# A change to a kernel

A Trainium2 kernel in raw Bass. Each change is traced through the code before it is run; then its result is given, and at the end why.

## The inputs

From the reference program:

~~~python
D_MODEL = 1024
BATCH = 1
SEQ = 256
DEPTH = 2
N_HEADS = 16
HEAD_DIM = D_MODEL // N_HEADS
N_MIXERS = 2
GRID_W = 64
NA_ROWS = 8
NA_COLS = 16
DIL_GROUPS = ((128, 1), (512, 4), (2048, 16))
N_GROUPS = len(DIL_GROUPS)
BAND_BLOCK = 128
D_FF = -(-8 * D_MODEL // (3 * 256)) * 256
RMS_EPS = 1e-6
NEG_INF = -1e30
N_A_LAYERS = (DEPTH + 1) // 2
N_B_LAYERS = DEPTH // 2
D_MIX = D_MODEL
GROUP_W = D_MIX // 4
HEAD_DIM_2 = 64
GLA_HEADS = GROUP_W // HEAD_DIM_2
GLA_GATE_RANK = 16
GLA_GATE_NORMALIZER = 16.0
GLA_CHUNK = 64
FOX_HEADS = GROUP_W // HEAD_DIM_2
FOX_BLOCK = 128
SSM_HEADS = GROUP_W // HEAD_DIM_2
SSM_HEAD_DIM = HEAD_DIM_2
SSM_GROUPS = 2
SSM_STATE = 128
SSM_CONV = 4
SSM_CHUNK = 128
SSM_XBC = GROUP_W + 2 * SSM_GROUPS * SSM_STATE
SC_GROUPS = 4
SC_CONV = 3
D_FF_2 = 2816
EPS = 1e-6
GLA_COLS = 4 * GROUP_W + GLA_GATE_RANK
FOX_COLS = 3 * GROUP_W + FOX_HEADS
SSM_COLS = GROUP_W + SSM_XBC + SSM_HEADS
SC_COLS = 3 * GROUP_W
_drawn_inputs = setup_inputs
def setup_inputs(seed=0):
    out = dict(first_inputs(seed))
    for name, value in second_inputs(seed + 1).items():
        if name != "x":
            out[name + "_2"] = value
    return out
def setup_inputs(seed=0):
    import zlib
    import numpy as np
    out = dict(_drawn_inputs(seed))
    spreads = {}
    factors = {'norm_ffn_post': 2.782,
     'ffn1_norm_2': 8.0,
     'mix_norm_2': 3.292,
     'gla_b_gate_2': 6.726,
     'gla_norm_2': 28.487,
     'fox_b_forget_2': 14.021,
     'fox_q_norm_2': 8.0,
     'fox_k_norm_2': 8.0,
     'fox_out_norm_2': 53.327,
     'ssm_conv_b_2': 19.191,
     'ssm_D_2': 26.72,
     'ssm_norm_2': 54.885,
     'sc_out_norm_2': 57.078,
     'ffn2_norm_2': 8.0}
    for name, (base, spread) in spreads.items():
        noise = np.random.default_rng([zlib.crc32(name.encode()), seed]).standard_normal(out[name].shape)
        drawn = base * np.exp(spread * noise) if base else spread * noise
        out[name] = jnp.asarray(drawn.astype(out[name].dtype))
    for name, factor in factors.items():
        out[name] = (out[name] * factor).astype(out[name].dtype)
    return out
~~~

## The kernel

This version passes the check below. Parts that the changes do not touch are left out, as marked.

~~~python
from contextlib import ExitStack
import numpy as np
from concourse import mybir
F32 = mybir.dt.float32
FR = mybir.dt.float32r
U32 = mybir.dt.uint32
ALU = mybir.AluOpType
ACT = mybir.ActivationFunctionType
AX = mybir.AxisListType
D = 1024
S = 256
FF = 2816
NF = FF // 128
NK = 8
NH = 16
RAW = 3
RING = 4
# ... lines 18 to 98 left out
    def up(self, *names):
        self.n += self.by
        for name in names:
            self.at[name if isinstance(name, tuple) else (name,)] = self.n
        return self.sem, self.by
    def of(self, *name):
        return self.sem, self.at[name] if self.known else 1
class Line:
    def __init__(self, on):
        self.on = on
        self.passed = {}
    def wait_ge(self, sem, n):
        if self.passed.get(sem.name, 0) < n:
            self.passed[sem.name] = n
            self.on.wait_ge(sem, n)
# ... lines 114 to 121 left out
BASE = [0, 16, 49, 89, 122, 155, 174, 207, 240, 259, 292]
TOK_FIRST = (1, 3, 4)
# ... lines 124 to 126 left out
def build(nc, w_all, x_in, w_gu, cst, dist, prm, post, rpb, out):
    ctx = ExitStack()
    with ctx:
        def sb(name, shape, dt=F32, align=32):
            return ctx.enter_context(nc.sbuf_tensor(name, shape, dt, align_bytes=align))
        def signal(name, by=1):
            return Signal(ctx.enter_context(nc.semaphore(name)), by)
        C = sb("C", [128, NCST])
        PR = sb("PR", [128, NPAR])
        gu = sb("gu", [16, 2, 256])
        ss = sb("ss", [128, 16])
        rr_ = sb("rr", [128, 2])
        rp_ = sb("rp", [128, 2])
# ... lines 140 to 147 stand in the diff
        def arena(specs):
            c = ExitStack()
            made = {}
            with c:
                for name, shape, dt in specs:
                    made[name] = c.enter_context(nc.sbuf_tensor(name, shape, dt))
# ... lines 154 to 157 left out
        AN = arena(att_of("n") + [("nV", [128, 2, D], F32), ("nq", [128, 4, 512], F32),
                                  ("nB", [128, NH * 384], F32), ("nrb", [128, 2, S], F32),
                                  ("ngb", [128, D], F32), ("ntm", [128, 2, D], F32), ("noh", [128, NK, S], FR),
                                  ("nol", [128, NK, S], FR), ("nsmA", [128, 4, 8], F32)])
        AD = arena([("doh", [128, NK, S], FR), ("dol", [128, NK, S], FR)] + att_of("d") +
                   [("dV", [128, 3, 2, D], F32), ("dq", [128, 6, 512], F32),
                    ("dD", [128, 2, 512], F32), ("dB", [128, 4, 1024], F32), ("dsmA", [128, 4, 8], F32)])
        AD["dgb"] = AD["dD"][:, :, :].rearrange("p a b -> p (a b)")
# ... lines 166 to 172 stand in the diff
                    ("hg4", [128, 512], F32)] + att_of("h") +
                   [("hxn", [128, 2, D], F32), ("hqk", [128, 2, 512], F32), ("hvz", [128, 2, 512], F32),
                    ("hvg", [128, 2, 512], F32), ("hka", [128, 2, S], F32), ("hcv", [128, 6, S], F32),
                    ("hd", [128, 6, S], F32), ("hy", [128, 2, 768], F32), ("hg1", [128, 512], F32),
                    ("hg2", [128, 512], F32), ("hg5", [128, 512], F32), ("hSS", [128, 3, 256], F32),
# ... lines 178 to 181 left out
        AH.update(arena([("fce", [128, 6, S], FR), ("fqa", [128, 2, S], FR), ("fg3", [128, 2, S], FR),
                         ("fg4", [128, 2, S], FR)]))
        H = AH
        cvf = H["hcv"][:, :, :].rearrange("p a b -> p (a b)")
        Xs, LS = H["hxn"][:, 0, 512:1024], H["hxn"][:, 1, :]
        Xd, Xe, Bt_, ST = cvf[:, 0:512], cvf[:, 512:768], cvf[:, 768:1024], cvf[:, 1024:1280]
        AT = H["hxb"][:, :, :].rearrange("p a b -> p (a b)")[:, 0:1024]
        c2 = H["hqk"][:, 0, :]
        fo = H["hxn"][:, 0, 0:512].rearrange("p (a b) -> p a b", a=2)
        P = [ctx.enter_context(nc.psum_tensor(f"P{i}", [128, 512], F32)) for i in range(8)]
        s_raw = [signal(f"s_raw{i}", 16) for i in range(RAW)]
        s_first = signal("s_first", 16)
        s_x = [[signal(f"s_x{t}{h}", 16) for h in range(2)] for t in range(2)]
        s_ident, s_prm, s_cst, s_gu, s_dist = (signal(n, 16) for n in ("s_ident", "s_prm", "s_cst", "s_gu", "s_dist"))
        s_rpb = [signal(f"s_rpb{i}", 16) for i in range(4)]
        s_post = signal("s_post", 16)
        s_out = [[signal(f"s_out{t}{h}", 16) for h in range(2)] for t in range(2)]
        mm, tx, ta, th = (signal(n) for n in ("pe_proj", "pe_turn", "pe_att", "pe_mix"))
        hi, ax, aa, af, ah = (signal(n) for n in ("act_wh", "act_x", "act_att", "act_ffn", "act_mix"))
        lo, vx, va, vf, vh = (signal(n) for n in ("dve_wl", "dve_x", "dve_att", "dve_ffn", "dve_mix"))
# ... lines 202 to 207 left out
        def grp(ap, n):
            return ap.rearrange("p (a b) -> p a b", a=n)
        def pair(ap, n):
            return ap.rearrange("p t (a b) -> p t a b", a=n)
        def flat(ap):
            return ap.rearrange("p a b -> p (a b)")
# ... lines 214 to 221 left out
        rb2 = rb[:, :].unsqueeze(1).broadcast_to([128, 2, S])
# ... lines 223 to 234 left out
            return ap.rearrange("p (j t) -> p t j", t=2)
        def near(ap):
            return ap.rearrange("p (t j) -> p t j", t=2)
        def tile(ap, t):
# ... lines 239 to 251 stand in the diff
        def sp_program(e):
            q = Line(e)
            def fetch(m):
                if m >= RAW:
                    q.wait_ge(*hi.of(m - RAW))
                    q.wait_ge(*lo.of(m - RAW))
                w = width(m)
                q.on.dma_start(raw[m % RAW][:, 0:w], w_all[m, :, 0:w]).then_inc(*s_raw[m % RAW].up(m))
            def gain_row(s, gb):
                if s:
                    q.wait_ge(*mm.of("half", s - 1, 1, 1))
                    q.wait_ge(*vx.of("lo", s, 1, 7))
                    q.wait_ge(*ax.of("sq", s, 1, 1))
# ... lines 265 to 275 left out
            for m in range(RAW, len(PL)):
# ... lines 277 to 285 left out
                if m == BASE[2] + 5:
                    q.wait_ge(*mm.of("half", 1, 1, 1))
                    q.wait_ge(*vx.of("lo", 2, 1, 7))
                    q.wait_ge(*ax.of("sq", 2, 1, 1))
# ... lines 290 to 304 left out
        def pe_program(e):
            t_ = Line(e)
            held = {}
            def claim(b):
                for sig, *name in held.pop(b, ()):
                    t_.wait_ge(*sig.of(*name))
            def mul(o, l, r, start, stop):
                return t_.on.matmul(o, l, r, start=start, stop=stop, skip_group_check=True)
            def turn(s, t, q):
                b = xbank(s, t, q)
                claim(b)
# ... lines 316 to 319 left out
                held[b] = [(vx, "lo", s, t, 4 * q + 3)]
            def factors(s, b=6):
                claim(b)
                t_.wait_ge(*gx.of("r", s))
                for t in range(2):
                    k = mul(P[b][:, toks(t)], rr_[:, t:t + 1].broadcast_to([128, 128]), ident, True, True)
                k.then_inc(*tx.up(("rb", s)))
                held[b] = [(vx, "rb", s)]
            def feat(s, m, b, c0=0, c1=8, between=None):
                n = 2 if PL[m][0] == "P" else 1
                h4 = wh[m % RING][:, 0:n * 1024].rearrange("p (j c n) -> p j c n", j=n, c=NK)
                l4 = wl[m % RING][:, 0:n * 1024].rearrange("p (j c n) -> p j c n", j=n, c=NK)
                if c0 == 0:
                    claim(b)
                t_.wait_ge(*hi.of(m))
                for j in range(n):
                    o = P[b][:, j * S:(j + 1) * S]
                    for c in range(c0, c1):
                        for t in range(2):
                            t_.wait_ge(*ax.of("hi", s, t, c))
                        mul(o, h4[:, j, c, :], xh[:, c, :], c == 0 and j == 0, False)
                        for t in range(2):
                            t_.wait_ge(*vx.of("lo", s, t, c))
                        mul(o, h4[:, j, c, :], xl[:, c, :], False, False)
                    t_.wait_ge(*lo.of(m))
                    for c in range(c0, c1):
                        k = mul(o, l4[:, j, c, :], xh[:, c, :], False, c == NK - 1)
                    if c1 == 8 and j == n - 1:
# ... lines 348 to 360 stand in the diff
                h3 = wh[m % RING][:, :].rearrange("p (c n) -> p c n", c=step)
                l3 = wl[m % RING][:, :].rearrange("p (c n) -> p c n", c=step)
                if m:
                    t_.wait_ge(*hi.of(m))
                for z in ((0, 1) if perm else (t,)):
                    t_.wait_ge(*ax.of("hi", s, z, c))
                xa, xb = ((tile(x[:, c, :], t) if perm else x[:, c, toks(t)]) for x in (xh, xl))
                for hf, b in enumerate(banks):
                    o = P[b][:, :]
                    if c == 0:
                        claim(b)
                    if m == 0:
                        t_.wait_ge(*hi.of(0, i, hf))
                    mul(o, xa, h3[:, i, halfs(hf)], c == 0, False)
                    t_.wait_ge(*(lo.of(0, i, hf) if m == 0 else lo.of(m)))
                    mul(o, xa, l3[:, i, halfs(hf)], False, False)
                    for z in ((0, 1) if perm else (t,)):
                        t_.wait_ge(*vx.of("lo", s, z, c))
                    k = mul(o, xb, h3[:, i, halfs(hf)], False, c == NK - 1)
                if names:
                    k.then_inc(*mm.up(*names))
            def tok(s, m, k0, banks, between=None, perm=False):
                step = 4 // len(banks[0])
                for i in range(step):
                    for t in range(2):
                        block(s, m, i, k0 + i, t, banks[t], [("piece", m)] if t and i == step - 1 else (), perm)
                    if between is not None and i % 2 and k0 + i < NK - 1:
                        between()
            def values_first(s, banks, start=None):
                m = BASE[s]
                for t in range(2):
                    for p in range(3):
                        for i in range(2):
                            block(s, m + p, i, 2 * p + i, t, banks[t], [("piece", m + p)] if t and i else ())
# ... lines 395 to 402 left out
            def gates_first(s):
# ... lines 404 to 406 left out
                def part(p, t):
                    g, c0 = place[p]
                    for i in range(4):
                        names = [("tok", s, g, t)] if p % 2 and i == 3 else []
                        if t and i == 3:
                            names.append(("piece", m + p))
                        block(s, m + p, i, c0 + i, t, (banks[g][t],), names)
                        if t == 0:
                            border(s, 4 * p + i)
                for t in range(2):
                    for p in range(3):
                        part(p, t)
                for t in range(2):
                    part(3, t)
# ... lines 421 to 427 stand in the diff
                        for j in range(2):
                            k = t_.on.transpose(P[b][:, j * S + t * 128:j * S + t * 128 + 128],
                                                AF["fth"][:, t, toks(2 * z + j)], ident)
                    k.then_inc(*tx.up(("th", s, z)))
                    held[b] = [(vf, "tl", s, z)]
            def half(s, m, order, opnd, ready, banks, split, after):
# ... lines 434 to 436 left out
                def rows(i, ts):
# ... lines 438 to 440 left out
                    t_.wait_ge(*hi.of(n))
                    t_.wait_ge(*ready(c)[0])
                    for t in ts:
                        b = banks[2 * hf + t]
                        o = P[b][:, :]
                        if i == first[hf]:
                            claim(b)
                        mul(o, ah_[:, toks(t)], wh[n % RING][:, halfs(i % 4)], i == first[hf], False)
                        t_.wait_ge(*lo.of(n))
                        mul(o, ah_[:, toks(t)], wl[n % RING][:, halfs(i % 4)], False, False)
                        t_.wait_ge(*ready(c)[1])
                        k = mul(o, al_[:, toks(t)], wh[n % RING][:, halfs(i % 4)], False, i == last[hf])
                        done = [("half", s, hf, t)] if i == last[hf] else []
                        if t == 1 and i % 4 == 3:
                            done.append(("piece", n))
                        if done:
                            k.then_inc(*mm.up(*done))
# ... lines 458 to 465 left out
                    for hf in range(2):
                        held[banks[2 * hf + t]] = [(vx, "free", s, hf, t)]
            def ffn(s):
                m = BASE[s]
                if s in TOK_FIRST:
# ... lines 471 to 481 stand in the diff
                    if s in POST:
                        if t == 1 and i == 41:
                            turn(s + 1, 0, 0)
                        if t == 1 and i == 43:
# ... lines 486 to 492 left out
                half(s, m + NF, DOWN, lambda c: (AF["fhh"][:, c, :], AF["fhl"][:, c, :]),
                     lambda c: (af.of("hh", s, c), vf.of("hl", s, c)), (2, 3, 4, 5), 2 if s in POST else 1, after)
            def scores_na(p):
                t_.wait_ge(*va.of("q", 0, p))
                for h in range(2):
                    claim(2 + h)
                for t in range(2):
                    for h in range(2):
                        q = AN["nq"][64 * h:64 * h + 64, p % 4, :]
                        k = mul(P[2 + h][:, t * S:(t + 1) * S], q[:, toks(t)], q[:, S:2 * S], True, True)
# ... lines 503 to 505 left out
            def probs(s, n, pA, banks, place):
                for h in range(2):
                    b = banks[h]
                    claim(b)
# ... lines 510 to 514 left out
            def values_na(p):
                b = 6 + p % 2
                claim(b)
                t_.wait_ge(*aa.of("V", 0, 3))
                for y in range(2):
                    for h in range(2):
                        t_.wait_ge(*aa.of("c", 0, p, h))
                        k = mul(P[b][64 * h:64 * h + 64, 0:S], AN["nV"][:, y, (2 * p + h) * 64:(2 * p + h) * 64 + 64],
# ... lines 523 to 609 left out
            def dil():
                t_.wait_ge(*s_cst.of(0))
                b0 = BASE[2]
# ... lines 613 to 617 left out
                for z in (1, 2):
                    banks = ((6, 7), (3, 5)) if z == 1 else ((0, 1), (2, 4))
                    for m in range(4):
                        tok(2, b0 + 4 * z + m, 2 * m, banks, None, True)
                        if z == 1 and m == 0:
                            claim(0)
                            t_.wait_ge(*vx.of("rb", 2))
# ... lines 625 to 664 left out
            def hybrid(s):
# ... lines 666 to 808 left out
                def gla_state():
                    claim(3)
                    claim(5)
                    t_.wait_ge(*ah.of("ket", s))
                    t_.wait_ge(*ah.of("vg", s, 1))
                    for c in range(3):
                        b, pb, t = (3, 5)[c % 2], 64 * (c % 2), c // 2
                        for f in range(2):
                            col = (c // 2) * 256 + f * 128
                            k = mul(P[b][:, col:col + 128], H["hg1"][pb:pb + 64, t * 256 + f * 128:t * 256 + f * 128 + 128],
# ... lines 819 to 822 left out
                def gla_out():
                    claim(2)
                    t_.wait_ge(*vh.of("at", s, 1))
                    for t in range(2):
                        for h in range(4):
                            f, pr = h // 2, h % 2
                            c = (pr * 4 + f * 2 + t) * 128
                            mul(P[2][:, t * 256 + h * 64:t * 256 + h * 64 + 64], AT[:, c:c + 128],
# ... lines 831 to 833 left out
                    for c in range(1, 4):
                        t, pb = c // 2, 64 * (c % 2)
                        for f in range(2):
                            k = mul(P[2][pb:pb + 64, t * 256 + f * 128:t * 256 + f * 128 + 128],
# ... lines 838 to 840 left out
                def flush(c):
                    b = YBANK[c]
                    claim(b)
                    t_.wait_ge(*vh.of("y", s, c))
                    for t in range(2):
                        for j in range(2):
                            k = t_.on.transpose(P[b][:, j * S + t * 128:j * S + t * 128 + 128],
# ... lines 848 to 854 stand in the diff
                held[2] = [(vh, "hex", s)]
                feat(s, m + 3, 3, 0, 8, extras)
                held[3] = [(vh, "xb", s, 2)]
                tok(s, m + 4, 0, ((4,), (5,)))
                tok(s, m + 5, 4, ((4,), (5,)))
# ... lines 860 to 871 left out
                feat(s, m + 8, 2, 0, 8, lambda: scores(1))
# ... lines 873 to 879 left out
                feat(s, m + 9, 4, 0, 8, second)
# ... lines 881 to 891 left out
                feat(s, m + 12, 1, 0, 8, gla_state)
# ... lines 893 to 898 left out
                def after(i, t):
                    if i == 0:
                        flush(0)
                    if i == 7:
                        claim(7)
                        t_.wait_ge(*ah.of("sq", s))
                        mul(P[7][:, :], cst_("blk", 128), Xd[:, :], True, True).then_inc(*th.up(("blk", s)))
# ... lines 906 to 928 left out
        def act_program(e):
            a = Line(e)
            step = {"at": 0}
            def high(m):
                w, r, k = width(m), m % RAW, m % RING
                a.wait_ge(*s_raw[r].of(m))
                if m >= RING:
                    a.wait_ge(*mm.of("piece", m - RING))
                a.on.activation(wh[k][:, 0:w], raw[r][:, 0:w], ACT.Copy).then_inc(*hi.up((m,)))
            def first_high(i):
                a.wait_ge(*(s_raw[0] if i else s_first).of(0))
                for hf in range(2):
                    n = slice(i * 1024 + hf * 512, i * 1024 + hf * 512 + 512)
                    a.on.activation(wh[0][:, n], raw[0][:, n], ACT.Copy).then_inc(*hi.up((0, i, hf), (0,)))
                step["at"] = 1
            def ahead(m):
                while step["at"] <= min(m + 1, len(PL) - 1):
                    high(step["at"])
                    step["at"] += 1
            def enter(s):
                a.wait_ge(*mm.of("half", s - 1, 1, 1))
                a.wait_ge(*vx.of("lo", s, 1, 7))
                for h in range(2):
                    for t in range(2):
                        a.wait_ge(*ax.of("sq", s, h, t))
            def turn(s, t, q):
# ... lines 955 to 957 left out
                for j in range(4):
                    c = 4 * q + j
                    a.on.activation(xh[:, c, toks(t)], P[b][:, toks(j)], ACT.Identity, bias=0.0,
                                    scale=par(name, l, c)).then_inc(*ax.up(("hi", s, t, c)))
            def squares(s, h, t):
                a.wait_ge(*(s_x[t][h].of(0) if s == 0 else vx.of("x", s - 1, h, t)))
                a.on.activation(SQJ[s][:, t, halfs(h)], xs[:, t, halfs(h)], ACT.Square, bias=0.0, scale=1.0,
                                accum_out=ss[:, 2 * h + t:2 * h + t + 1]).then_inc(*ax.up(("sq", s, h, t)))
# ... lines 966 to 975 left out
            def first_two(s):
                m = BASE[s]
                ahead(m)
                turn(s, 1, 1)
                ahead(m + 1)
                squares(s, 1, 1)
                root(rr_[:, :], nw[:, 0, 0:2], ax, gx.of("v", s), "root", s)
                ahead(m + 2)
            def post_squares(s, h, t, banks):
                a.wait_ge(*mm.of("half", s, h, t))
                a.on.activation(SQJ[s + 1][:, t, halfs(h)], P[banks[2 * h + t]][:, :], ACT.Square, bias=0.0, scale=1.0,
                                accum_out=ss[:, 8 + 2 * h + t:9 + 2 * h + t]).then_inc(*ax.up(("psq", s, h, t)))
            def post_root(s, t):
                root(ss[:, 14 + t:15 + t], nw[:, 1, t:t + 1], ax, vx.of("pv", s, t), "proot", s, t)
            def post_end(s, banks):
                m = BASE[s + 1]
                ahead(m)
                if s not in TOK_FIRST:
# ... lines 994 to 999 left out
                if s not in TOK_FIRST:
# ... lines 1001 to 1015 left out
            def gates_first(s):
# ... lines 1017 to 1019 left out
                enter(s)
                a.wait_ge(*gx.of("r", s))
                for t in range(2):
                    a.wait_ge(*mm.of("tok", s, 0, t))
                    a.on.activation(AF["fg"][:, t, :], P[t][:, :], ACT.Silu, bias=0.0,
# ... lines 1025 to 1031 stand in the diff
            def ffn(s):
                m = BASE[s]
                fs, fg, fh = AF["fs"], AF["fg"], AF["fh"]
                if s in TOK_FIRST:
                    gates_first(s)
                else:
# ... lines 1038 to 1052 stand in the diff
                for p in range(11):
                    ahead(min(m + NF + p + 2, BASE[s + 1] - (1 if s in POST else 0)))
                    if s in POST and p == 5:
                        for t in range(2):
                            post_squares(s, 0, t, (2, 3, 4, 5))
# ... lines 1058 to 1063 left out
            def exp(s, i, pA, sm, rows, scale):
# ... lines 1065 to 1067 left out
                for z, (c0, w) in enumerate(rows):
                    n = a.on.activation(pA[:, c0:c0 + w], pA[:, c0:c0 + w], ACT.Exp, bias=sm[:, i % 4, 2 + z:3 + z],
                                        scale=scale, accum_out=sm[:, i % 4, 4 + z:5 + z])
                n.then_inc(*ah.up(("e", s, i)))
            def turned_probs(s, i, tA, bank, w):
# ... lines 1073 to 1075 left out
                a.on.activation(tA[:, 0:w], P[bank][:, 0:w], ACT.Copy).then_inc(*ah.up(("c", s, i)))
            def exps(s, n, pA, sm, rows, scale):
                for h in range(2):
# ... lines 1079 to 1082 left out
                    for z, (c0, w) in enumerate(rows):
                        k = a.on.activation(pA[h][:, c0:c0 + w], pA[h][:, c0:c0 + w], ACT.Exp, bias=sm[:, q, 2 + z:3 + z],
                                            scale=scale, accum_out=sm[:, q, 4 + z:5 + z])
                    k.then_inc(*aa.up(("e", s, n, h)))
            def both_probs(s, n, tA, banks):
                for h in range(2):
# ... lines 1089 to 1091 left out
                    a.on.activation(tA[h][:, :], P[banks[h]][:, :], ACT.Copy).then_inc(*aa.up(("c", s, n, h)))
            def out_na(p):
                a.wait_ge(*ta.of("o", 0, p))
                a.on.activation(AN["noh"][:, p, :], P[6 + p % 2][:, 0:S], ACT.Copy).then_inc(*ax.up(("oh", 0, p)))
            def out_dil(f):
                a.wait_ge(*ta.of("o", 2, 2 * f + 1))
                a.on.activation(far(AD["doh"][:, f, :]), near(P[6 + f % 2][:, 0:S]), ACT.Copy).then_inc(*ax.up(("oh", 2, f)))
# ... lines 1099 to 1112 left out
            def na():
# ... lines 1114 to 1123 left out
                a.wait_ge(*mm.of("piece", 3))
# ... lines 1125 to 1146 left out
            def dil():
                b0 = BASE[2]
# ... lines 1149 to 1151 left out
                for z in range(3):
# ... lines 1153 to 1159 left out
                    a.wait_ge(*mm.of("piece", b0 + 4 * z + 3))
# ... lines 1161 to 1189 left out
                drain(2, b0 + 36, attend)
            def hybrid(s):
# ... lines 1192 to 1224 left out
                a.on.activation(flat(H["hext"][:, :, :]), P[7][:, 0:48], ACT.Copy).then_inc(*ah.up(("ext", s)))
# ... lines 1226 to 1244 left out
                a.wait_ge(*mm.of("piece", m + 5))
# ... lines 1246 to 1254 left out
                a.on.activation(Xs[:, :], P[1][:, :], ACT.Copy).then_inc(*ah.up(("xs", s)))
                a.wait_ge(*th.of("bt", s))
                a.on.activation(Bt_[:, :], P[2][:, 0:256], ACT.Copy).then_inc(*ah.up(("bt", s)))
# ... lines 1258 to 1277 left out
                a.wait_ge(*mm.of("piece", m + 7))
# ... lines 1279 to 1282 left out
                a.on.activation(ST[:, :], P[4][:, 0:256], ACT.Copy).then_inc(*ah.up(("st", s)))
# ... lines 1284 to 1300 left out
                a.on.activation(g1[:, :], P[1][:, :], ACT.Copy).then_inc(*ah.up(("ket", s)))
                a.wait_ge(*vh.of("o", s, 3))
                a.on.activation(c2, flat(fo), ACT.Square).then_inc(*ah.up(("osq", s)))
# ... lines 1304 to 1306 left out
                a.wait_ge(*mm.of("piece", m + 11))
# ... lines 1308 to 1322 left out
                for f in range(2):
                    for hb in range(2):
                        p0, c0 = 64 * hb, f * 128 + 64 * hb
# ... lines 1326 to 1341 left out
                a.on.activation(Xd[:, :], Xd[:, :], ACT.Exp, bias=0.0, scale=-0.5).then_inc(*ah.up(("sr", s)))
                a.wait_ge(*vh.of("scn", s))
                a.wait_ge(*mm.of("piece", m + 14))
                a.on.activation(YOP[6][0], c2, ACT.Copy).then_inc(*ah.up(("yh", s, 6)))
# ... lines 1346 to 1359 left out
        def dve_program(e):
            v = Line(e)
            step = {"at": 0}
            def low(m):
                w, r, k = width(m), m % RAW, m % RING
                v.wait_ge(*hi.of(m))
                if m >= RING:
                    v.wait_ge(*mm.of("piece", m - RING))
                v.on.tensor_tensor(wl[k][:, 0:w], raw[r][:, 0:w], wh[k][:, 0:w].bitcast(F32),
                                   ALU.subtract).then_inc(*lo.up(m))
            def first_low(i):
                for hf in range(2):
                    n = slice(i * 1024 + hf * 512, i * 1024 + hf * 512 + 512)
                    v.wait_ge(*hi.of(0, i, hf))
                    v.on.tensor_tensor(wl[0][:, n], raw[0][:, n], wh[0][:, n].bitcast(F32),
                                       ALU.subtract).then_inc(*lo.up((0, i, hf), (0,)))
                step["at"] = 1
            def ahead(m):
                while step["at"] <= min(m + 1, len(PL) - 1):
                    low(step["at"])
                    step["at"] += 1
            def enter(s):
                v.wait_ge(*mm.of("half", s - 1, 1, 1))
                v.wait_ge(*ax.of("sq", s, 1, 1))
            def turn(s, t, q):
                b = xbank(s, t, q)
                name, l = GAINS[s]
                v.wait_ge(*ax.of("hi", s, t, 4 * q + 3))
                for j in range(4):
                    c = 4 * q + j
                    v.on.scalar_tensor_tensor(xl[:, c, toks(t)], P[b][:, toks(j)], par(name, l, c),
                                              xh[:, c, toks(t)].bitcast(F32), ALU.mult,
                                              ALU.subtract).then_inc(*vx.up(("lo", s, t, c)))
            def factors(s, b=6):
                v.wait_ge(*tx.of("rb", s))
                v.on.tensor_copy(rb[:, :], P[b][:, 0:256]).then_inc(*vx.up(("rb", s)))
            def first_two(s):
                m = BASE[s]
                ahead(m)
                turn(s, 1, 1)
                ahead(m + 1)
                factors(s)
                ahead(m + 2)
            def add(s, hf, t, banks, scale):
                v.wait_ge(*mm.of("half", s, hf, t))
                v.on.scalar_tensor_tensor(xs[:, t, halfs(hf)], P[banks[2 * hf + t]][:, :], scale, xs[:, t, halfs(hf)],
                                          ALU.mult, ALU.add).then_inc(*vx.up(("x", s, hf, t), ("free", s, hf, t)))
# ... lines 1407 to 1414 left out
            def gained(s, hf, t, gb, tmp, banks):
                v.wait_ge(*s_post.of(s))
                v.wait_ge(*ax.of("psq", s, hf, t))
                v.on.tensor_tensor(tmp[:, t, halfs(hf)], P[banks[2 * hf + t]][:, :], gb[:, halfs(hf)],
                                   ALU.mult).then_inc(*vx.up(("free", s, hf, t)))
            def post_first(s, t, gb, tmp, banks):
                v.wait_ge(*ax.of("psq", s, 0, t))
                v.on.tensor_scalar(ss[:, 12 + t:13 + t], ss[:, 8 + t:9 + t], 1.0 / D, EPS, ALU.mult,
                                   ALU.add).then_inc(*vx.up(("pre", s, t)))
                gained(s, 0, t, gb, tmp, banks)
            def post_tile(s, t, gb, tmp, banks):
                vv, qq, dst = nw[:, 1, t:t + 1], nw[:, 1, 16 + t:17 + t], ss[:, 14 + t:15 + t]
                v.wait_ge(*ax.of("psq", s, 1, t))
                v.wait_ge(*vx.of("pre", s, t))
                v.on.scalar_tensor_tensor(vv, ss[:, 10 + t:11 + t], 1.0 / D, ss[:, 12 + t:13 + t], ALU.mult,
                                          ALU.add).then_inc(*vx.up(("pv", s, t)))
                gained(s, 1, t, gb, tmp, banks)
                v.wait_ge(*ax.of("proot", s, t))
# ... lines 1433 to 1436 left out
                v.on.scalar_tensor_tensor(dst, qq, 1.5, dst, ALU.add, ALU.mult).then_inc(*vx.up(("pr", s, t)))
                v.wait_ge(*vx.of("pr", s, t))
                for q in range(2):
                    v.wait_ge(*vx.of("free", s, q, t))
                    v.on.scalar_tensor_tensor(xs[:, t, halfs(q)], tmp[:, t, halfs(q)], dst, xs[:, t, halfs(q)], ALU.mult,
                                              ALU.add).then_inc(*vx.up(("x", s, q, t)))
            def post_end(s, gb, tmp, banks):
                m = BASE[s + 1]
                ahead(m)
                if s not in TOK_FIRST:
# ... lines 1447 to 1450 left out
                if s not in TOK_FIRST:
# ... lines 1452 to 1457 left out
            def gates_first(s):
# ... lines 1459 to 1461 left out
                ahead(BASE[s] + 4)
                for t in range(2):
                    v.wait_ge(*mm.of("tok", s, 1, t))
                    v.wait_ge(*af.of("ts", s, t))
                    v.on.scalar_tensor_tensor(AF["fth"][:, t, :], P[(2, 4)[t]][:, :], rr_[:, t:t + 1], AF["fg"][:, t, :],
# ... lines 1467 to 1473 stand in the diff
                    k.then_inc(*vf.up(("tl", s, z), ("hl", s, 2 * z), ("hl", s, 2 * z + 1)))
            def ffn(s):
                m = BASE[s]
                j0 = 4 if s in TOK_FIRST else 0
                if s in TOK_FIRST:
                    gates_first(s)
                else:
                    first_two(s)
                    enter(s)
                fs, fg, fh = AF["fs"], AF["fg"], AF["fh"]
                def rest(j):
# ... lines 1485 to 1504 stand in the diff
                        gates_turn(s)
                rest(NF - 1)
                banks = (2, 3, 4, 5)
                for p in range(11):
                    ahead(min(m + NF + p + 2, BASE[s + 1] - (1 if s in POST else 0)))
# ... lines 1510 to 1522 left out
            def scores(s, i, bank, pA, sm, rows, bias, scale):
# ... lines 1524 to 1528 left out
                for z, (c0, w) in enumerate(rows):
                    n = v.on.tensor_tensor_reduce(pA[:, c0:c0 + w], P[bank][:, c0:c0 + w], bias[z], 1.0, -3e38, ALU.add,
# ... lines 1531 to 1585 left out
            def out_na(p):
                v.wait_ge(*ax.of("oh", 0, p))
                v.on.tensor_tensor(AN["nol"][:, p, :], P[6 + p % 2][:, 0:S], AN["noh"][:, p, :].bitcast(F32),
                                   ALU.subtract).then_inc(*vx.up(("ol", 0, p)))
            def out_dil(f):
                v.wait_ge(*ax.of("oh", 2, f))
# ... lines 1592 to 1599 left out
            def na():
# ... lines 1601 to 1609 left out
                v.wait_ge(*vx.of("rb", 0))
                v.on.tensor_scalar(rq[:, 0, :], rb[:, :], 0.125, None, ALU.mult)
                v.on.tensor_copy(rq[:, 1, :], rb[:, :]).then_inc(*va.up(("rq", 0)))
                for f in range(8):
# ... lines 1614 to 1616 left out
                    v.wait_ge(*mm.of("piece", 4 + f))
# ... lines 1618 to 1635 left out
            def dil():
                b0 = BASE[2]
# ... lines 1638 to 1644 left out
                for f in range(8):
                    for z in range(3):
# ... lines 1647 to 1651 left out
                        v.wait_ge(*mm.of("piece", b0 + 12 + 3 * f + z))
# ... lines 1653 to 1682 left out
                drain(2, b0 + 36, attend, AD["dgb"], AD["dtmp"])
            def hybrid(s):
# ... lines 1685 to 1693 left out
                def feat(dst, b, piece, name):
                    v.wait_ge(*mm.of("piece", piece))
                    v.wait_ge(*vx.of("rb", s))
                    v.on.tensor_tensor(dst, grp(P[b][:, :], 2), rb2, ALU.mult).then_inc(*vh.up(name))
                def conv(f):
                    v.wait_ge(*ah.of("conv", s, f))
                    for k in range(1, 4):
                        v.on.scalar_tensor_tensor(cv[:, f, :], xb[:, f, k:k + S], par("ssm_conv_w_2", l, 6 * k + f),
                                                  cv[:, f, :], ALU.mult, ALU.add).then_inc(*vh.up(("conv", s, f, k)))
# ... lines 1703 to 1719 left out
                def state(c):
# ... lines 1721 to 1724 left out
                    for f in range(2):
                        for hb in range(2):
                            p0, c0 = 64 * hb, f * 128 + 64 * hb
# ... lines 1728 to 1733 left out
                def total(src, n, acc, ready, *name):
                    v.wait_ge(*ready)
                    v.on.tensor_reduce(acc, grp(src, n), AX.X, ALU.add).then_inc(*vh.up(name))
                def short(f):
# ... lines 1738 to 1746 left out
                    for k in range(1, 3):
                        v.on.scalar_tensor_tensor(cvv, hu[:, f, k:k + S], par("sc_conv_w_2", l, 2 * k + f), cvv, ALU.mult,
                                                  ALU.add).then_inc(*vh.up(("s", k, s, f)))
# ... lines 1750 to 1758 left out
                v.wait_ge(*mm.of("piece", m + 2))
                v.on.tensor_tensor(H["hex"][0:24, :], P[2][0:24, 0:S], rb[0:24, :], ALU.mult).then_inc(*vh.up(("hex", s)))
# ... lines 1761 to 1774 left out
                v.on.tensor_tensor(den, P[7][:, 8:12], nacs[:, 0:4], ALU.add).then_inc(*vh.up(("den", s)))
# ... lines 1776 to 1783 left out
                v.on.tensor_tensor(grp(Xe[:, :], 4), grp(Xd[:, 0:256], 4), bc(den, 64), ALU.mult).then_inc(*vh.up(("xe", s)))
# ... lines 1785 to 1818 left out
                v.on.tensor_tensor(Xs, Xs, P[3][:, :], ALU.add).then_inc(*vh.up(("yd", s)))
# ... lines 1820 to 1824 left out
                v.on.tensor_tensor(Xs[:, 256:512], Xs[:, 256:512], Xe[:, :], ALU.add).then_inc(*vh.up(("ys", s)))
# ... lines 1826 to 1854 left out
                for pr in range(2):
                    v.wait_ge(*th.of("at", s, pr))
                    v.on.copy_predicated(grp(AT[:, pr * 512:(pr + 1) * 512], 4), mk,
                                         grp(P[(3, 5)[pr]][:, :], 4)).then_inc(*vh.up(("at", s, pr)))
# ... lines 1859 to 1895 left out
                v.wait_ge(*ah.of("sr", s))
# ... lines 1897 to 1921 left out
        def pool_program(e):
            g = Line(e)
            def root(dst, slot, w, src, n, sig, ready, vname, rname, act):
                vv, qq = nw[:, slot, 0:w], nw[:, slot, 16:16 + w]
                g.wait_ge(*ready)
                g.on.tensor_scalar(vv, src, 1.0 / n, EPS, ALU.mult, ALU.add).then_inc(*sig.up(vname))
# ... lines 1928 to 1932 left out
                g.on.tensor_scalar(qq, qq, -0.5, 1.5, ALU.mult, ALU.add).then_inc(*sig.up(rname + (3,)))
                g.wait_ge(*sig.of(*rname, 3))
                g.on.tensor_tensor(dst, dst, qq, ALU.mult).then_inc(*sig.up(rname))
            def means(s):
                for h in range(2):
                    for t in range(2):
                        g.wait_ge(*ax.of("sq", s, h, t))
                g.on.tensor_tensor(ss[:, 4:6], ss[:, 0:2], ss[:, 2:4], ALU.add).then_inc(*gx.up(("sum", s)))
                root(rr_[:, :], 0, 2, ss[:, 4:6], D, gx, gx.of("sum", s), ("v", s), ("r", s), ax.of("root", s))
            def enter(s):
                g.wait_ge(*mm.of("half", s - 1, 1, 1))
                g.wait_ge(*vx.of("lo", s, 1, 7))
# ... lines 1945 to 1955 left out
            def hybrid(s):
# ... lines 1957 to 1968 left out
                for i in range(2):
                    g.on.tensor_tensor(zb[:, i, :], H["hext"][:, i, 16:24], par("bias8", l, 0, 8),
                                       ALU.add).then_inc(*gh.up(("zb", s, i)))
                g.wait_ge(*ah.of("zl", s))
                for i in range(2):
# ... lines 1974 to 1976 left out
                    g.on.tensor_tensor(nlf[:, i, :], nlf[:, i, :], e16[:, i, 0:4], ALU.add).then_inc(*gh.up(("nlf", s, i)))
                    g.on.tensor_scalar(dtv[:, i, :], zb[:, i, 4:8], 0.0, None, ALU.max).then_inc(*gh.up(("d0", s, i)))
                    g.wait_ge(*gh.of("d0", s, i))
                    g.on.tensor_tensor(dtv[:, i, :], dtv[:, i, :], e16[:, i, 4:8], ALU.add).then_inc(*gh.up(("dt", s, i)))
# ... lines 1981 to 2032 left out
def constants():
# ... lines 2034 to 2036 left out
    def put(name, a):
        c[:, CCOLS[name]:CCOLS[name] + a.shape[1]] = a
# ... lines 2039 to 2044 left out
    put("seg", np.tile((j % 64 != 0).astype(np.float32), (128, 1)))
# ... lines 2046 to 2059 left out
def packed(inputs):
# ... lines 2061 to 2087 left out
    def put(name, l, a):
        prm[:, PCOLS[name, l]:PCOLS[name, l] + a.shape[1]] = a
    for l in range(2):
# ... lines 2091 to 2093 left out
        for name in ("fox_q_norm_2", "fox_k_norm_2"):
            put(name, l, np.tile(inputs[name][l], 2)[:, None])
        for name in ("ssm_conv_w_2", "sc_conv_w_2"):
            put(name, l, inputs[name][l].reshape(-1, 128).T)
        both = np.concatenate([inputs["fox_b_forget_2"][l], inputs["ssm_dt_bias_2"][l]])
        put("bias8", l, np.tile(both, (128, 1)))
        for name in ("ssm_A_log_2", "ssm_D_2"):
            put(name, l, np.tile(inputs[name][l], (128, 1)))
# ... lines 2102 to 2131 left out
~~~

## The check

Each version is built for the chip and then run in the instruction-level simulator with its race detector on. The run must end, and the outputs must be finite and agree with the reference within bounds. A version can fail by a data race, a semaphore race, a deadlock, NaN or inf, wrong values, a read of memory that it has not written, or a refusal by the build. The simulator fills memory that was never written with NaN and refuses most reads of bytes that still belong to an earlier tile.

## Change 1, to the kernel above

~~~diff
--- before.py
+++ after.py
@@ -140,8 +140,8 @@
         nw = sb("nw", [128, 4, 32])
         rb = sb("rb", [128, S])
         xs = sb("xs", [128, 2, D], F32, 1024)
-        xh = sb("xh", [128, NK, S], FR)
-        xl = sb("xl", [128, NK, S], FR)
+        xx = sb("xx", [128, NK, 2, S], FR)
+        xh, xl = xx[:, :, 0, :], xx[:, :, 1, :]
         raw = [sb(f"raw{i}", [128, PW]) for i in range(RAW)]
         wh = [sb(f"wh{i}", [128, PW], FR) for i in range(RING)]
         wl = [sb(f"wl{i}", [128, PW], FR) for i in range(RING)]
@@ -166,7 +166,7 @@
         AD["dtmp"] = AD["dB"][:, 0:2, :]
         AD["dsj"] = AD["dq"][:, 0:4, :].rearrange("p (a b) c -> p a (b c)", a=2)
         AF = arena([("fhh", [128, NF, S], FR), ("fhl", [128, NF, S], FR),
-                    ("fs", [128, 2, S], F32), ("fg", [128, 2, 512], F32), ("fh", [128, 3, S], F32),
+                    ("fs", [128, 2, S], F32), ("ft", [128, 2, S], F32), ("fg", [128, 2, 512], F32), ("fh", [128, 3, S], F32),
                     ("fgb", [128, D], F32), ("ftm", [128, 2, D], F32), ("fsj", [128, 2, D], F32),
                     ("fth", [128, 2, 512], F32)])
         AH = arena([("hce", [128, 6, S], F32), ("hqa", [128, 2, S], F32), ("hg3", [128, 512], F32),
@@ -239,13 +239,17 @@
             return far(ap)[:, t, :]
         def xbank(s, t, q):
             return 6 + (q if s <= 4 else t)
-        def fbank(s, j):
-            return (7, 0, 1, 6)[j % 4] if s in TOK_FIRST else (0, 1, 7, 6)[j % 4]
+        def fbanks(s, j):
+            if s in TOK_FIRST and j < 6:
+                return {4: (7, 3), 5: (5, 6)}[j]
+            if s not in TOK_FIRST and j < 2:
+                return (((0, 1), (2, 3)) if s == 7 else ((0, 3), (1, 4)))[j]
+            return (0, 1) if (j % 2 == 0) == (s in TOK_FIRST) else (7, 6)
         SQJ = {0: AN["ntm"], 1: AN["nV"], 2: AF["fsj"], 3: AD["dsj"], 5: AF["fsj"], 6: H["hxn"], 8: AF["fsj"],
                9: H["hxn"]}
         SQJ[4] = SQJ[7] = AF["fsj"]
         YOP = {4: (H["fce"][:, 0:2, :], H["fce"][:, 2:4, :]), 2: (H["fce"][:, 4:6, :], H["fqa"][:, :, :]),
-               0: (H["fg3"][:, :, :], H["fg4"][:, :, :]), 6: (xh[:, 6:8, :], xl[:, 6:8, :])}
+               0: (H["fg3"][:, :, :], H["fg4"][:, :, :]), 6: (xx[:, 6, :, :], xx[:, 7, :, :])}
         YOP = {c: tuple(flat(v) for v in vs) for c, vs in YOP.items()}
         NPA, NTA = ([AN[n + str(h)] for h in range(2)] for n in ("npA", "ntA"))
         DPA, DTA = ([AD[n + str(h)] for h in range(2)] for n in ("dpA", "dtA"))
@@ -348,13 +352,30 @@
                         k.then_inc(*mm.up(("piece", m)))
                     if j == 0 and between is not None:
                         between()
-            def first_two(s):
+            def beside(s, m, banks, c0=0, c1=8):
+                h4 = wh[m % RING][:, :].rearrange("p (j c n) -> p j c n", j=2, c=NK)
+                l4 = wl[m % RING][:, :].rearrange("p (j c n) -> p j c n", j=2, c=NK)
+                t_.wait_ge(*hi.of(m))
+                for j, b in enumerate(banks):
+                    if c0 == 0:
+                        claim(b)
+                    for c in range(c0, c1):
+                        for t in range(2):
+                            t_.wait_ge(*ax.of("hi", s, t, c))
+                            t_.wait_ge(*vx.of("lo", s, t, c))
+                        mul(P[b][:, :], h4[:, j, c, :], flat(xx[:, c, :, :]), c == 0, False)
+                    t_.wait_ge(*lo.of(m))
+                    for c in range(c0, c1):
+                        k = mul(P[b][:, 0:S], l4[:, j, c, :], xh[:, c, :], False, c == NK - 1)
+                    if c1 == 8:
+                        k.then_inc(*mm.up(("piece", m) if j else ("gate", m)))
+            def first_two(s, put, banks):
                 m = BASE[s]
-                feat(s, m, 0, 0, 4)
+                put(s, m, banks[0], 0, 4)
                 turn(s, 1, 1)
-                feat(s, m + 1, 1, 0, 4)
-                feat(s, m, 0, 4, 8)
-                feat(s, m + 1, 1, 4, 8)
+                put(s, m + 1, banks[1], 0, 4)
+                put(s, m, banks[0], 4, 8)
+                put(s, m + 1, banks[1], 4, 8)
                 factors(s)
             def block(s, m, i, c, t, banks, names=(), perm=False):
                 step = 4 // len(banks)
@@ -421,7 +442,7 @@
                     held[banks[0][t]] = [(af, "ts", s, t)]
                     held[banks[1][t]] = [(vf, "th", s, t)]
             def gates_turn(s):
-                for z, b in ((0, 3), (1, 5)):
+                for z, b in ((0, 2), (1, 4)):
                     claim(b)
                     for t in range(2):
                         t_.wait_ge(*vf.of("th", s, t))
@@ -471,11 +492,12 @@
                     gates_first(s)
                     factors(s)
                 else:
-                    first_two(s)
+                    first_two(s, beside, (fbanks(s, 0), fbanks(s, 1)))
                 for j in range(4 if s in TOK_FIRST else 0, NF):
                     if s in TOK_FIRST or j >= 2:
-                        feat(s, m + j, fbank(s, j))
-                    held[fbank(s, j)] = [(vf, "g", s, j)]
+                        beside(s, m + j, fbanks(s, j))
+                    for b in fbanks(s, j):
+                        held[b] = [(vf, "sum", s, j, int(b == fbanks(s, j)[1]))]
                     if s in TOK_FIRST and j == 4:
                         gates_turn(s)
                 def after(i, t):
@@ -848,7 +870,7 @@
                                                 H["hy"][:, t, (c + j) * 128:(c + j + 1) * 128], ident)
                     k.then_inc(*th.up(("y", s, c)))
                     held[b] = [(vh, "yl", s, c)]
-                first_two(s)
+                first_two(s, feat, (0, 1))
                 held[0] = [(vh, "xb", s, 0)]
                 held[1] = [(vh, "xb", s, 1)]
                 feat(s, m + 2, 2)
@@ -1025,7 +1047,7 @@
                                     scale=rr_[:, t:t + 1]).then_inc(*af.up(("ts", s, t)))
                     ahead(m + 3 + t)
             def gates_turn(s):
-                for z, b in ((0, 3), (1, 5)):
+                for z, b in ((0, 2), (1, 4)):
                     a.wait_ge(*tx.of("th", s, z))
                     k = a.on.activation(flat(AF["fhh"][:, 2 * z:2 * z + 2, :]), P[b][:, :], ACT.Copy)
                     k.then_inc(*af.up(("hh", s, 2 * z), ("hh", s, 2 * z + 1)))
@@ -1038,15 +1060,25 @@
                     first_two(s)
                     enter(s)
                     a.on.preload_act_table_set(SILU)
-                for j in range(4 if s in TOK_FIRST else 0, NF):
+                j0 = 4 if s in TOK_FIRST else 0
+                def aside(j, z):
+                    a.wait_ge(*mm.of("piece" if z else "gate", m + j))
+                    if j > j0:
+                        a.wait_ge(*vf.of("sum", s, j - 1, z))
+                    a.on.activation(AF["ft"][:, z, :], P[fbanks(s, j)[z]][:, S:2 * S],
+                                    ACT.Copy).then_inc(*af.up(("side", s, j, z)))
+                for j in range(j0, NF):
                     if j:
                         ahead(m + j + 2)
                     if s in TOK_FIRST and j == 5:
                         gates_turn(s)
+                    aside(j, 0)
                     a.wait_ge(*vf.of("g", s, j))
-                    if j >= (6 if s in TOK_FIRST else 2):
+                    if j >= j0 + 2:
                         a.wait_ge(*vf.of("h", s, j - 2))
                     a.on.activation(fs[:, j % 2, :], fg[:, j % 2, 0:S], ACT.Silu).then_inc(*af.up(("s", s, j)))
+                    aside(j, 1)
+                    ahead(m + j + 3)
                     a.wait_ge(*vf.of("h", s, j))
                     a.on.activation(AF["fhh"][:, j, :], fh[:, j % 3, :], ACT.Copy).then_inc(*af.up(("hh", s, j)))
                 a.on.preload_act_table_set(LNEXP)
@@ -1467,7 +1499,7 @@
                                               ALU.mult, ALU.mult).then_inc(*vf.up(("th", s, t)))
                 factors(s)
             def gates_turn(s):
-                for z, b in ((0, 3), (1, 5)):
+                for z, b in ((0, 2), (1, 4)):
                     v.wait_ge(*af.of("hh", s, 2 * z))
                     k = v.on.tensor_tensor(flat(AF["fhl"][:, 2 * z:2 * z + 2, :]), P[b][:, :],
                                            flat(AF["fhh"][:, 2 * z:2 * z + 2, :]).bitcast(F32), ALU.subtract)
@@ -1485,20 +1517,32 @@
                     v.wait_ge(*af.of("hh", s, j))
                     v.on.tensor_tensor(AF["fhl"][:, j, :], fh[:, j % 3, :], AF["fhh"][:, j, :].bitcast(F32),
                                        ALU.subtract).then_inc(*vf.up(("hl", s, j)))
+                def both(j, z):
+                    v.wait_ge(*mm.of("piece" if z else "gate", m + j))
+                    v.wait_ge(*af.of("side", s, j, z))
+                    v.on.tensor_tensor(fg[:, j % 2, z * S:z * S + S], P[fbanks(s, j)[z]][:, 0:S], AF["ft"][:, z, :],
+                                       ALU.add).then_inc(*vf.up(("sum", s, j, z)))
                 for j in range(j0, NF):
-                    if j:
+                    if s in TOK_FIRST and j == 4:
                         ahead(m + j + 1)
-                    gj = fg[:, j % 2, :]
-                    v.wait_ge(*mm.of("piece", m + j))
-                    v.wait_ge(*vx.of("rb", s))
+                        v.wait_ge(*vf.of("th", s, 1))
+                    gj, sj = fg[:, j % 2, :], fs[:, j % 2, :]
                     if j >= j0 + 2:
                         v.wait_ge(*vf.of("h", s, j - 2))
-                    v.on.tensor_tensor(grp(gj, 2), grp(P[fbank(s, j)][:, :], 2), rb2, ALU.mult).then_inc(*vf.up(("g", s, j)))
+                    both(j, 0)
+                    v.wait_ge(*vx.of("rb", s))
+                    v.wait_ge(*vf.of("sum", s, j, 0))
+                    v.on.tensor_tensor(gj[:, 0:S], gj[:, 0:S], rb[:, :], ALU.mult).then_inc(*vf.up(("g", s, j)))
+                    ahead(m + j + 2)
                     v.wait_ge(*af.of("s", s, j))
+                    v.on.tensor_tensor(sj, sj, rb[:, :], ALU.mult).then_inc(*vf.up(("sr", s, j)))
+                    both(j, 1)
+                    v.wait_ge(*vf.of("sr", s, j))
+                    v.wait_ge(*vf.of("sum", s, j, 1))
                     if j >= j0 + 3:
                         v.wait_ge(*af.of("hh", s, j - 3))
                         v.wait_ge(*vf.of("hl", s, j - 3))
-                    v.on.tensor_tensor(fh[:, j % 3, :], fs[:, j % 2, :], gj[:, S:2 * S], ALU.mult).then_inc(*vf.up(("h", s, j)))
+                    v.on.tensor_tensor(fh[:, j % 3, :], sj, gj[:, S:2 * S], ALU.mult).then_inc(*vf.up(("h", s, j)))
                     if j > j0:
                         rest(j - 1)
                     if s in TOK_FIRST and j == 5:
~~~

### Trace

1. Hunks in order.
- `xh`, `xl` become views of one tensor `xx` [128,8,2,256], same bytes.
- AF gains `ft` [128,2,256] fp32.
- `fbank` becomes `fbanks`, one bank for the gate and one for the up part.
- `YOP[6]` becomes `xx[:,6,:,:]`, `xx[:,7,:,:]`.
- PE: new `beside`, new signal ("gate", m). `first_two` takes `put` and banks.
- `gates_turn` banks (3,5) become (2,4) on PE, ACT and DVE.
- PE `ffn`: `held[b]` is (vf,"sum",s,j,z).
- Hybrid passes `feat, (0,1)`, as before.
- ACT: new `aside`, extra `ahead(m+j+3)`.
- DVE: new `both`, in-place scalings of `gj` and `sj`, moved `ahead`, new wait on "th".

2. Arithmetic. `mul(P[b][:, :], h4[:,j,c,:], flat(xx[:,c,:,:]))` has N=512, one bank, with hi·xh in columns 0:256 and hi·xl in 256:512. The lo matmuls add into 0:256. Only c==0 with c0==0 starts, and it covers the whole bank. In `first_two` four distinct banks are open, so no start clears another group's bits. ACT copies 256:512 to `ft`, DVE adds 0:256. h = silu(g·rb)·rb·u, equal to the old product. `xx[:,c,:,:]` flattens contiguously. The values agree.

3. Bank collision ACT against DVE. `both` waits for `af "side"` before reading. PE reclaims after "sum", which follows "side". The Trainium skill (PSUM — Partial Sum Buffer) forbids two engines on one bank at once, reads included, and these waits separate them.

4. Banks, s in TOK_FIRST. j=4: (7,3), 5: (5,6), 6: (0,1), 7: (7,6), 20: (0,1), 21: (7,6). `factors` holds bank 6 until "rb", and j=5 claims it. Banks 0,1 are held by "ts". `gates_turn` claims 2 and 4, held by "th", and releases them through "tl". `half` claims 2,3,4,5: bank 3 by ("sum",4,1), bank 5 by ("sum",5,0). `turn(s+1)` claims 6,7 held by the sums of j=21. Each reuse has a claim.

5. Banks, other s (5, 7, 8). s=5: j=0 (0,3), j=1 (1,4), j=2 (7,6), j=3 (0,1), j=21 (0,1). s=7 uses (0,1),(2,3). Does a claim in `first_two` wait on something that needs later PE work? The previous `half` banks are held by ("free", s-1, hf, t), raised by DVE `add` or `gained` after PE's "half", which is earlier in PE order. The drain code of the preceding stage is left out, as are the final holders of banks 0 to 4 after hybrid.

6. Deadlock, s=1, m=16, RING=4. DVE `gates_first` lows up to 21, PE gate pieces are 16..19. DVE j=4: `ahead(21)` issues low(22), needing piece 18 and hi(22). ACT issues high(20), high(21) in `gates_first`, and at j=4 `ahead(22)` issues high(22) and high(23), needing piece 19, done. PE `beside(20)` needs lo(20), issued. ACT `aside(4,0)`, DVE `both(4,0)`, g, then `ahead(22)` low(23), whose hi is issued. ACT s, `aside(4,1)`, `ahead(23)` high(24), which needs piece 20 (done) and fetch(24), which waits hi and lo of 21 (done). General trip j: DVE low(m+j+3) needs hi(m+j+3), issued by ACT in trip j−1, and piece m+j−1. ACT high(m+j+4) needs lo(m+j+1), issued in DVE trip j−2. No cycle.

7. `gates_turn`: PE after j=4 needs "th", done early. ACT at j=5 waits tx "th". DVE runs it after j=5. PE j=5 needs bank 6 ("rb", early), j=6 banks 0,1, j=7 the sums of trips 4 and 5. The chain closes. Last trip j=21: ACT high(m+25) needs piece m+21 and lo(m+22), issued by DVE in trip 19, while PE `half` needs only hi and lo of m+22 first.

8. s=5, m=155: ACT and DVE `first_two` reach 158. Trip 0: ACT high(159) needs piece 155 and lo(156). DVE low(159) comes in trip 1, after "g", and PE needs it at j=4. PE `factors` precedes "rb", which DVE copies in `first_two`. PE j=2 claims 7 ("lo") and 6 ("rb"). Progress holds.

9. `ft`. ACT writes `ft[:,z]` after ("sum", j−1, z) when j>j0. DVE reads after "side". At j0 the earlier users of these arena bytes matter: both branches run `enter(s)` on ACT first, in `gates_first` or after `first_two`. The previous ffn's reads are covered by "half" of s−1. Inserting `ft` shifts `fg` to `fth` by 2 KiB against the other arenas. `fsj`, written by `squares` before `enter`, now overlaps different bytes of AN, AD or AH. `fsj` moves from offset 70656 to 72704, 8 KiB long, if the arenas share a base. The arena addresses and `att_of` sizes are left out, so the overlap cannot be formed.

10. `fg`. For TOK_FIRST, ACT "ts" wrote `fg[:,t,:]` and DVE "th" read it. DVE now waits `vf "th" s,1` at j=4 before writing, which covers both. For j≥j0+2 DVE waits ("h", j−2), which followed the wait on ("s", j−2), so ACT's read of `fg` is finished. The in-place scale waits ("sum",j,0). `both(j,1)` writes columns 256:512, disjoint from ACT's silu read. The product waits "sr" and ("sum",j,1).

11. `fs`. ACT writes after ("h", j−2). DVE scales in place after "s". For non-TOK_FIRST stages DVE's `enter` precedes all writes. For TOK_FIRST the writes follow ACT signals that come after ACT's `enter`.

12. Weight ring. ("piece", m) is on the last lo matmul of j=1. The Trainium skill (TensorE: Matmul & The Clock Gate) states that matmuls complete in program order, so it covers j=0's reads. `mm.up` counts rise by one per increment on one engine, and the extra "gate" increments are counted by name.

13. `YOP[6]`. ACT writes `xx[:,6,:,:]` (xh6 and xl6) after `mm "piece" m+14`, which presumably is the last read of x on PE, the same four 256-blocks in total as before: xh6, xh7, xl6, xl7. ACT now overwrites xl6, written by DVE "lo" and read by PE before that piece. DVE overwrites xh7, which it read itself in `turn` long before. The DVE write line is left out. The next `turn` rewrites after "half", with ACT now writing xh7 over DVE data and DVE xl6 over ACT data, both consumed by PE before the transposes.

14. Operands: `both` has one PSUM input. ACT reads PSUM and writes fp32 SBUF. `xh[:, c, toks(t)]` indexes a view, contiguous per c. Growth is 2 KiB in AF, and the total cannot be formed.

15. Weighing. No printed line shows a fault. The riskiest new accesses are ACT's and DVE's reads of one bank, closed by `v.wait_ge(*af.of("side", s, j, z))`, and `fg` reuse at j=4, closed by the "th" wait. Remaining risk is a race from the arena shift or unseen bank holders. A pass is expected.

Verdict before the run: it passes the check (chance of passing: 66 in 100).

### Result

The version passed the check. It also gave the right result on a Trainium2 chip.

## Why change 1 passed

A near version failed with a data race:

~~~text
PsumBankConflict: PSUM bank conflict (core 0): Activation READ(P) and the earlier PE WRITE(P) both use PSUM bank 7, partitions 0-31, and nothing orders them: the earlier instruction is PE instruction #880 and engine Activation is only synchronized with PE instructions through #872.
Prior Instruction I-7946 :  PE Matmult out=[dt.float32@P_set+3584:[[4096, 128], [1, 256]]] in=[dt.float32r@xx_set+3584:[[4096, 128], [1, 256]], dt.float32r@wl0_set+1920:[[2048, 128], [1, 128]]] start_tensor_calc=False stop_tensor_calc=True tile_size=(128, 128) tile_position=(0, 0)  update:S[pe_proj]++1
[cut]
~~~

From that version to this one (the hunks that bear on the fault; 4 others are left out):

~~~diff
--- before.py
+++ after.py
@@ -242,13 +240,10 @@
         def xbank(s, t, q):
             return 6 + (q if s <= 4 else t)
-        def fpair(s, j):
-            b0, b1 = fbanks(s, j)
-            return PZ[:, b0:b1 + 1:b1 - b0, :, :]
         def fbanks(s, j):
             if s in TOK_FIRST and j < 6:
-                return {4: (3, 7), 5: (5, 6)}[j]
+                return {4: (7, 3), 5: (5, 6)}[j]
             if s not in TOK_FIRST and j < 2:
                 return (((0, 1), (2, 3)) if s == 7 else ((0, 3), (1, 4)))[j]
-            return (0, 1) if (j % 2 == 0) == (s in TOK_FIRST) else (6, 7)
+            return (0, 1) if (j % 2 == 0) == (s in TOK_FIRST) else (7, 6)
         SQJ = {0: AN["ntm"], 1: AN["nV"], 2: AF["fsj"], 3: AD["dsj"], 5: AF["fsj"], 6: H["hxn"], 8: AF["fsj"],
                9: H["hxn"]}
@@ -369,12 +364,10 @@
                             t_.wait_ge(*ax.of("hi", s, t, c))
                             t_.wait_ge(*vx.of("lo", s, t, c))
-                        k = mul(P[b][:, :], h4[:, j, c, :], flat(xx[:, c, :, :]), c == 0, False)
-                    if c1 == 8 and j:
-                        k.then_inc(*mm.up(("side", m)))
+                        mul(P[b][:, :], h4[:, j, c, :], flat(xx[:, c, :, :]), c == 0, False)
                     t_.wait_ge(*lo.of(m))
                     for c in range(c0, c1):
                         k = mul(P[b][:, 0:S], l4[:, j, c, :], xh[:, c, :], False, c == NK - 1)
-                if c1 == 8:
-                    k.then_inc(*mm.up(("piece", m)))
+                    if c1 == 8:
+                        k.then_inc(*mm.up(("piece", m) if j else ("gate", m)))
             def first_two(s, put, banks):
                 m = BASE[s]
@@ -1068,17 +1061,23 @@
                     enter(s)
                     a.on.preload_act_table_set(SILU)
-                for j in range(4 if s in TOK_FIRST else 0, NF):
+                j0 = 4 if s in TOK_FIRST else 0
+                def aside(j, z):
+                    a.wait_ge(*mm.of("piece" if z else "gate", m + j))
+                    if j > j0:
+                        a.wait_ge(*vf.of("sum", s, j - 1, z))
+                    a.on.activation(AF["ft"][:, z, :], P[fbanks(s, j)[z]][:, S:2 * S],
+                                    ACT.Copy).then_inc(*af.up(("side", s, j, z)))
+                for j in range(j0, NF):
                     if j:
                         ahead(m + j + 2)
                     if s in TOK_FIRST and j == 5:
                         gates_turn(s)
-                    a.wait_ge(*mm.of("side", m + j))
-                    if j > (4 if s in TOK_FIRST else 0):
-                        a.wait_ge(*vf.of("sum", s, j - 1))
-                    a.on.activation(grp(AF["ft"][:, :], 2), fpair(s, j)[:, :, 1, :], ACT.Copy).then_inc(*af.up(("side", s, j)))
+                    aside(j, 0)
                     a.wait_ge(*vf.of("g", s, j))
-                    if j >= (6 if s in TOK_FIRST else 2):
+                    if j >= j0 + 2:
                         a.wait_ge(*vf.of("h", s, j - 2))
                     a.on.activation(fs[:, j % 2, :], fg[:, j % 2, 0:S], ACT.Silu).then_inc(*af.up(("s", s, j)))
+                    aside(j, 1)
+                    ahead(m + j + 3)
                     a.wait_ge(*vf.of("h", s, j))
                     a.on.activation(AF["fhh"][:, j, :], fh[:, j % 3, :], ACT.Copy).then_inc(*af.up(("hh", s, j)))
~~~

The tightest place is ACT's copy of columns `S:2 * S` from a bank whose columns `0:S` PE still fills with the `l4` matmuls. The Trainium skill (PSUM — Partial Sum Buffer) states the rule: two engines on one bank and quadrant at once collide, even at disjoint columns. The message applies the same rule.

This version puts `k.then_inc(*mm.up(("piece", m) if j else ("gate", m)))` on the last `l4` matmul of each bank, and `aside` waits with `a.wait_ge(*mm.of("piece" if z else "gate", m + j))`. ACT therefore reads a bank only after every write to it. The gate copy overlaps only PE's writes to other banks.

The near version raised `("side", m)` on the last `h4` matmul of j=1, and ACT read both banks on that signal. Eight `l4` matmuls into the second bank still followed, which matches #880 − #872 = 8. The named instruction writes 256 columns at `P_set+3584` = 7·512, bank 7. It reads `wl0_set+1920` = 1024 + 7·128, so j=1, c=7, and `xx_set+3584` = 7·512, so `xh[:, 7, :]`. Ring slot 0 with bank 7 second is likely s=1, j=4, piece 20, banks (3, 7). The message does not print the ACT instruction; it is likely the copy into `ft`. The near version on the chip: not run.

The trace in hindsight. The pass rested on steps 3, 6 to 8 and 10, whose counts hold, except that step 8 starts from a wrong stage. The risk that the near version shows, ACT's read against PE's `l4` writes, was never posed: step 3 covers ACT against DVE and PE's reclaim, and step 12 places "piece" on the last lo matmul only for the weight ring.

Step 9 is false in "`fsj` moves from offset 70656 to 72704". The sum 45056 + 2048 + 4096 + 3072 + 4096 + 8192 gives 66560, moving to 68608.

Steps 5 and 8 are false in their stage numbers. `BASE` gives 33 pieces, NF + 11, to s=1, 3, 4, 6, 7 and 9, but only 19 to s=5 and s=8, which are hybrid stages (`SQJ[6]` and `SQJ[9]` are `H["hxn"]`). The other ffn stages are therefore 6, 7 and 9, and step 8's case is s=6, m=174, where the same offsets from m hold.

Steps 5, 9 and 13 rested on left-out lines, step 13 on "presumably". The run with the race detector settles, for the check, the arena shift, the unseen bank holders and `YOP[6]`.

To carry over. When a change lets ScalarE or VectorE read part of a PSUM bank that matmuls fill in several passes, check that the wait covers the last matmul into that bank and quadrant, not only the last one into the columns read.
